# A change to a kernel

A Trainium2 kernel in raw Bass. Each change is traced through the code before it is run; then its result is given, and at the end why.

## The inputs

From the reference program:

~~~python
D_MODEL = 1024
BATCH = 1
SEQ = 2048
DEPTH = 1
CTX_LEN = 256
GRID_W = 64
W_LRU = D_MODEL // 2
W_POOL = D_MODEL // 4
W_CONF = D_MODEL // 4
W_MIX = W_LRU + W_POOL + W_CONF
LRU_HEADS = 8
LRU_HD = W_LRU // LRU_HEADS
LRU_CONV = 4
LRU_C = 8.0
POOL_WINDOWS = (2, 4, 8, 16)
POOL_GROUPS = len(POOL_WINDOWS)
POOL_GD = W_POOL // POOL_GROUPS
CONF_K = 31
IN_WIDTHS = (W_LRU, W_LRU, W_POOL, W_POOL, W_CONF, W_CONF, W_CONF)
N_IN = sum(IN_WIDTHS)
IN_SPLITS = tuple(int(v) for v in np.cumsum(IN_WIDTHS)[:-1])
EPS = 1e-6
LN_EPS = 1e-5
kernel_name = "hybrid_lru_pool_conformer_dit"
~~~

The reference program's inputs, by name, type and shape:

~~~text
x: float32 [1, 2048, 1024]
c: float32 [1, 1024]
ctx: float32 [1, 256, 1024]
c_ctx: float32 [1024]
w_mod: float32 [1, 1024, 3072]
b_mod: float32 [1, 3072]
g_pre: float32 [1, 1024]
w_in: float32 [1, 1024, 2304]
lru_conv_w: float32 [1, 4, 512]
lru_conv_b: float32 [1, 512]
lru_wa: float32 [1, 2, 8, 64, 64]
lru_ba: float32 [1, 2, 512]
lru_wx: float32 [1, 2, 8, 64, 64]
lru_bx: float32 [1, 2, 512]
lru_lambda: float32 [1, 2, 512]
pool_w: float32 [1, 4, 64, 64]
pool_scale: float32 [1, 256]
conf_dw: float32 [1, 31, 256]
conf_dw_b: float32 [1, 256]
conf_ln_g: float32 [1, 256]
conf_ln_b: float32 [1, 256]
conf_pw: float32 [1, 256, 256]
w_out: float32 [1, 1024, 1024]
g_post: float32 [1, 1024]
~~~

## The kernel

This version passes the check below. Parts that the changes do not touch are left out, as marked.

~~~python
import concourse.bass as bass
from concourse import mybir
from contextlib import ExitStack
P = 128
D = 1024
SEQ = 2048
CTX = 256
KD = D // P
CH = 512
NCH = SEQ // CH
TPC = CH // P
NT_IN = 18
V_LRU, G_LRU, V_POOL, G_POOL, V_CONF, GG_CONF, G_CONF = 0, 4, 8, 10, 12, 14, 16
N_LRU = 4
CONF_K = 31
HALO = CONF_K // 2
PH = 8
EPS = 1e-6
LN_EPS = 1e-5
PAR = {}
_n = 0
for _name, _w in (("c", 16), ("b_mod", 16), ("g_pre", 8), ("lru_ba", 8), ("lru_bx", 8), ("lam", 8),
# ... lines 23 to 26 left out
N_PAR = _n
ORDER = [0, 1, 12, 14, 13, 15, 2, 3, 8, 9, 4, 5, 6, 7, 10, 11, 16, 17]
UNITS = [(o, c) for c in range(NCH) for o in (0, 1)] + [(o, c) for o in range(2, NT_IN) for c in range(NCH)]
N_CU = N_LRU
def unit_of(tile, chunk):
    return N_CU + UNITS.index((ORDER.index(tile), chunk))
STEPS = N_LRU * (NCH + 1)
PIECES = ["ctx", 1, 0, NCH - 1, 2]
LAST_PIECE = [0, 3, 4, 4, 4]
LAST_USE = [0, 3, NCH, NCH, 3]
CONF_FIRST = 3
GATES_AFTER = [8 + 2 * min(q, CONF_FIRST) + 3 * max(q - CONF_FIRST, 0) for q in range(STEPS)]
CONF_JOBS = [(i, c) for i in (0, 1) for c in range(NCH)]
TAPS_IN_STEP = [13, 14, 17, 14, 13]
def tap_plan():
    taps = [(j, k) for j in range(len(CONF_JOBS)) for k in range(CONF_K)]
    plan = [[] for _ in range(STEPS)]
    for q in range(CONF_FIRST, STEPS):
        n = TAPS_IN_STEP[q % (NCH + 1)] if q + 1 < STEPS else len(taps)
        plan[q], taps = taps[:n], taps[n:]
    first = [min(q for q in range(STEPS) if (j, 0) in plan[q]) for j in range(len(CONF_JOBS))]
    last = [max(q for q in range(STEPS) if (j, CONF_K - 1) in plan[q]) for j in range(len(CONF_JOBS))]
    return plan, first, last
TAPS_BEHIND = 5
SIDE_BEHIND = ("mu", "pmm", "pw", "pool")
TAP_PLAN, JOB_FIRST, JOB_LAST = tap_plan()
JOB_LOAD = [CONF_FIRST - 1, CONF_FIRST] + [JOB_LAST[j - 2] + 1 for j in range(2, len(CONF_JOBS))]
assert all(l < f for l, f in zip(JOB_LOAD, JOB_FIRST))
def splits_before(q):
    t, s = divmod(q, NCH + 1)
    return (2 * NCH + 1) * t + (2 * s - 1 if s else 0)
def mixer_kernel(nc, x, ctx, par, w_mod, b_gate, g_post, w_in, gate_w, pool_w, conf_pw, w_out,
# ... lines 59 to 61 left out
    ACT = mybir.ActivationFunctionType
    ALU = mybir.AluOpType
    es = ExitStack()
    with es:
        base = (nc.sbuf_base + 31) // 32 * 32
        end = nc.sbuf_usable_end
        def at(name, shape, off, dt=f32):
            return nc.alloc_sbuf_tensor_at(name, shape, dt, offset=off)
        class Area:
            def __init__(self, off, limit):
                self.off, self.limit = off, limit
            def take(self, name, shape, dt=f32):
                t = at(name, shape, self.off, dt)
                n = 4
                for v in shape[1:]:
                    n *= v
                self.off += (n + 31) // 32 * 32
                assert self.off <= self.limit, (name, self.off, self.limit)
                return t
# ... lines 81 to 87 left out
        wraw = fixed.take("wraw", [P, KD, P])
# ... lines 89 to 108 left out
        sph = a3.take("sph", [P, 2, CH], f32r)
        spl = a3.take("spl", [P, 2, CH], f32r)
# ... lines 111 to 132 left out
        py = a4.take("py", [P, CH])
# ... lines 134 to 160 left out
        def col(i, n=1):
            return sml[:, i:i + n]
# ... lines 163 to 172 left out
        def par_col(name, i=0, n=1):
            return prm[:, PAR[name] + i:PAR[name] + i + n]
        bank = [es.enter_context(nc.psum_tensor(f"bank{i}", [P, CH], f32)) for i in range(8)]
# ... lines 176 to 183 left out
        def sem(name):
            return es.enter_context(nc.semaphore(name))
# ... lines 186 to 195 left out
        s_wr, s_whi, s_wlo = sem("w_raw_in"), sem("w_hi"), sem("w_lo")
# ... lines 197 to 200 left out
        s_sh, s_sl, s_pg, s_sig = sem("split_hi"), sem("split_lo"), sem("gates_done"), sem("sigmoids")
# ... lines 202 to 224 left out
        GROUPS = [("ctx", CTX // P)] + [(c, TPC) for c in range(NCH)]
        def tiles_before(g):
            return 0 if g == 0 else CTX // P + TPC * (g - 1)
        def group_cols(g):
            return (c3, c3 + CTX) if g == 0 else ((g - 1) * CH, g * CH)
        def rows(g, i, k0, k1):
            if g == 0:
                return cbuf[:, i, k0:k1, :]
            a = (g - 1) * CH + i * P
            return xg[:, k0:k1, a:a + P]
        def low_place(g, k):
            return hcl[:, k, :] if g == 0 else xTl[:, k, (g - 1) * CH:g * CH]
        def slices(ap):
            return ap.rearrange("p (k j) -> p k j", j=P)
        def early_w(t):
            if t < 2:
                return wh[:, t], wl[:, t]
            a = c3 + CTX + (t - 2) * P
            return xTh[:, :, a:a + P], ewl[:, t - 2]
        W_JOBS = [(t, early_w(t)) for t in range(4)] + [(ORDER[o], (wh[:, o % 2], wl[:, o % 2])) for o in range(2, NT_IN)]
        def w_slot_free(w):
            if w < 4:
                return 0
            o = w - 2 - 2
            return N_CU + max(n for n, (oo, c) in enumerate(UNITS) if oo == o) + 1
        def w_job_of(o):
            return o if o < 2 else o + 2
        def step_chunks(s):
            return (None, None) if s == 0 else (s - 1, NCH - s)
        def xc_piece(c):
            return xc[:, 0:CTX] if c is None or c == "ctx" else xc[:, CTX + c * CH:CTX + (c + 1) * CH]
        LN_JOBS = list(range(NCH))
        POOL_JOBS = [(i, c) for c in range(NCH) for i in (0, 1)]
        rest = [("unit", n) for n in range(GATES_AFTER[-1] + 1, len(UNITS))]
        TAIL, rest = rest[:-2], rest[-2:]
        side = [("wo", k) for k in range(KD)]
        side[3:3], side[6:6] = [("gmm", 0)], [("gmm", 1)]
        side += [("item", k) for k in range(KD)]
        for c in range(NCH + 1):
            now, before = c < NCH, c > 0
            steps = [("mu", c) if now else None, ("swish", c - 1) if before else None,
                     ("pmm", 2 * c - 1) if before else None, ("pool", 2 * c) if now else None,
                     rest.pop(0) if rest and now else None, ("var", c) if now else None, ("pw", c - 1) if before else None,
                     ("pool", 2 * c + 1) if now else None, ("pmm", 2 * c) if now else None,
                     rest.pop(0) if rest and now else None]
            if c == 1:
                TAIL.append(("gate", 0))
            for token in [token for token in steps if token]:
                TAIL.append(token)
                if c and side and token[0] in SIDE_BEHIND:
                    TAIL.append(side.pop(0))
        TAIL += side
        assert not rest
        ITEMS = [(c, k) for c in range(NCH) for k in range(KD)]
        TILES = [(c, i) for c in range(NCH) for i in range(TPC)]
        STAGE5 = []
        for n, (c, i) in enumerate(TILES):
            STAGE5.append(("tile", n))
            if c + 1 < NCH:
                STAGE5 += [("item", (c + 1) * KD + m) for m in range(3 * i, min(3 * i + 3, KD))]
        @block.sync
        def _(sp):
            sp.dma_start(prm[:], par).then_inc(s_par, 16)
            def load_rows(g):
                src = ctx if g == 0 else x[(g - 1) * CH:g * CH, :]
                for i in range(GROUPS[g][1]):
                    sp.dma_start(rows(g, i, 0, KD), src[i * P:(i + 1) * P, :].rearrange("p (k j) -> p k j", j=P)).then_inc(s_xin[g], 16)
            def load_pos(g):
                if g >= 2:
                    sp.wait_ge(s_pad, TPC * (g - 1))
                sp.dma_start(posr[:], pos_row[g - 1]).then_inc(s_pr, 16)
            def load_w(w):
                if w >= 1:
                    sp.wait_ge(s_wlo, w)
                sp.dma_start(wraw[:], w_in[W_JOBS[w][0]]).then_inc(s_wr, 16)
            def store_out(n):
                sp.wait_ge(s_of, n + 1)
                sp.dma_start(out[n * P:(n + 1) * P, :], tout[:, n % 2, :]).then_inc(s_out[n % 2], 16)
# ... lines 303 to 321 left out
            def store_u(U):
                sp.wait_ge(s_ev, U + 1)
                if U < N_CU:
                    dst, n = uc_dram[U], CTX
                else:
                    o, c = UNITS[U - N_CU]
                    dst, n = u_dram[ORDER[o], :, c * CH:(c + 1) * CH], CH
                sp.dma_start(dst, ustage[:, U % 2, 0:n]).then_inc(s_us[U % 2], 16)
# ... lines 330 to 339 left out
            def load_item(n):
                c, k = ITEMS[n]
                if n >= 3:
                    sp.wait_ge(s_zl, n - 2)
                if c == 0 and k == 4:
                    sp.wait_ge(s_pys, 32)
                if c == 0 and k == 6:
                    sp.wait_ge(s_lys, 32)
                sp.dma_start(yb[:, n % 3, :], y_dram[k, :, c * CH:(c + 1) * CH]).then_inc(s_yg[n % 3], 16)
                gt = (G_LRU + k) if k < 4 else (G_POOL + k - 4) if k < 6 else (G_CONF + k - 6)
                sp.dma_start(gb[:, n % 3, :], u_dram[gt, :, c * CH:(c + 1) * CH]).then_inc(s_yg[n % 3], 16)
            def load_wo(k):
                if k >= 2:
                    sp.wait_ge(s_wol, k - 1)
                sp.dma_start(wor[:, k % 2, :], w_out[k * P:(k + 1) * P, :]).then_inc(s_wor[k % 2], 16)
            for kind, n in TAIL:
                if kind == "gate":
                    sp.wait_ge(s_pu, N_CU + len(UNITS))
                    sp.wait_ge(s_wlo, len(W_JOBS))
                    sp.wait_ge(s_ys, 64 * N_LRU)
                    for b in range(2):
                        sp.wait_ge(s_us[b], 16 * (N_CU + len(UNITS)) // 2)
                    load_wo(0)
                    load_wo(1)
# ... lines 364 to 400 left out
            for b in range(2):
                sp.wait_ge(s_out[b], 16 * len(TILES) // 2)
        @block.gpsimd
        def _(pool):
            g = nc.gpsimd
            def round_hi(dst, src):
                return g.tensor_scalar(dst, src, 1.0, 1.0, ALU.mult, ALU.mult)
            g.memset(ident[:], 0.0).then_inc(s_id, 1)
# ... lines 409 to 411 left out
            def add_rows(gi):
                pool.wait_ge(s_xin[gi], 16 * TPC)
                pool.wait_ge(s_pr, 16 * gi)
                for i in range(TPC):
                    r = rows(gi, i, 0, KD // 2)
                    g.tensor_tensor(out=r, in0=r, in1=slices(posr[:, i, :]), op=ALU.add).then_inc(s_pad, 1)
            def hi_group(gi, ks=range(KD)):
                a, b = group_cols(gi)
                for k in ks:
                    idx = 8 * gi + k
                    pool.wait_ge(s_f, idx + 1)
                    if gi == NCH and k == 0:
                        pool.wait_ge(s_pu, N_CU)
                    round_hi(xTh[:, k, a:b], fbuf[:, idx % 4, 0:b - a]).then_inc(s_hh, 1)
            first, second = range(0, KD // 2), range(KD // 2, KD)
            add_rows(1)
# ... lines 428 to 440 left out
            def load_gate_w(t):
                if t:
                    pool.wait_ge(s_gwl, 2 * t)
                g.dma_start(gwr[:], gate_w[t]).then_inc(s_gw, 16)
            def load_v(p):
                t, j = divmod(p, NCH + 1)
                if p >= 2:
                    pool.wait_ge(s_cv, p - 1)
                c = PIECES[j]
                if c == "ctx":
                    pool.wait_ge(s_us[t % 2], 16 * (t // 2 + 1))
                    g.dma_start(vbuf[:, p % 2, 2:2 + CTX], uc_dram[t]).then_inc(s_v[p % 2], 16)
                else:
                    a, b = max(c * CH - 2, 0), min((c + 1) * CH + 1, SEQ)
                    U = unit_of(V_LRU + t, NCH - 1)
                    for back in (0, 1):
                        pool.wait_ge(s_us[(U - back) % 2], 16 * ((U - back) // 2 + 1))
                    off = a - (c * CH - 2)
                    g.dma_start(vbuf[:, p % 2, off:off + b - a], u_dram[V_LRU + t, :, a:b]).then_inc(s_v[p % 2], 16)
            def gate_w_hi(t):
                pool.wait_ge(s_gw, 16 * (t + 1))
                if t:
                    pool.wait_ge(s_pg, (NCH + 1) * t)
                else:
                    pool.wait_ge(s_gz, 2)
                for i, h in enumerate((slice(0, 64), slice(64, 128))):
                    round_hi(gwh[h, :, h], gwr[h]).then_inc(s_gwh, 1)
                    pool.wait_ge(s_gwh, 2 * t + i + 1)
            def split_hi(q):
                t, s = divmod(q, NCH + 1)
                pool.wait_ge(s_cv, (NCH + 1) * t + LAST_PIECE[s] + 1)
                if q:
                    pool.wait_ge(s_pg, q)
                f, b = step_chunks(s)
                if s == 0:
                    round_hi(sph[:, 0, 0:CTX], xc_piece(None)).then_inc(s_sh, 1)
                else:
                    round_hi(sph[:, 0, :], xc_piece(f)).then_inc(s_sh, 1)
                    round_hi(sph[:, 1, :], xc_piece(b)).then_inc(s_sh, 1)
            def gated_input(q):
                s = q % (NCH + 1)
                f, b = step_chunks(s)
                n = CTX if s == 0 else CH
                for d, c in enumerate((f, b)):
                    pool.wait_ge(s_sig, 4 * q + d + 3)
                    I = Ib[:, d, 0:n]
                    g.tensor_tensor(out=I, in0=I, in1=xc_piece(c), op=ALU.mult).then_inc(s_ix, 1)
            def add_y(q):
                t, s = divmod(q, NCH + 1)
                if s < 3:
                    return
                for d, c in enumerate(step_chunks(s)):
                    pool.wait_ge(s_st, 2 * q + d + 1)
                    yc = yrow[:, c * CH:(c + 1) * CH]
                    g.tensor_tensor(out=yc, in0=yc, in1=Qb[:, d, :], op=ALU.add).then_inc(s_ya, 1)
                pool.wait_ge(s_ya, 4 * t + 2 * (s - 3) + 2)
                for c in step_chunks(s):
                    g.dma_start(y_dram[t, :, c * CH:(c + 1) * CH], yrow[:, c * CH:(c + 1) * CH]).then_inc(s_ys, 16)
            def load_conf(j):
# ... lines 500 to 503 left out
                for tile in (V_CONF + i, GG_CONF + i):
                    U = unit_of(tile, min(c + 1, NCH - 1))
                    for back in (0, 1):
                        pool.wait_ge(s_us[(U - back) % 2], 16 * ((U - back) // 2 + 1))
                a, b = max(c * CH - HALO, 0), min((c + 1) * CH + HALO, SEQ)
                off = a - (c * CH - HALO)
                g.dma_start(cz[:, off:off + b - a], u_dram[V_CONF + i, :, a:b]).then_inc(s_cl[j % 2], 16)
                g.dma_start(cg[:, off:off + b - a], u_dram[GG_CONF + i, :, a:b]).then_inc(s_cl[j % 2], 16)
            def store_conf(j):
                i, c = CONF_JOBS[j]
                pool.wait_ge(s_ct, j + 1)
                g.dma_start(cv_dram[i, :, c * CH:(c + 1) * CH], cgb[:, j % 2, 0:CH]).then_inc(s_cst[j % 2], 16)
            load_gate_w(0)
            load_v(0)
            load_v(1)
            gate_w_hi(0)
            split_hi(0)
            load_v(2)
            load_v(3)
            for q in range(STEPS):
                t, s = divmod(q, NCH + 1)
                more = t + 1 < N_LRU
                here, after = (NCH + 1) * t, (NCH + 1) * (t + 1)
                if s == NCH and more:
                    gate_w_hi(t + 1)
                if s == 1:
                    load_v(here + 4)
                if q + 1 < STEPS:
                    split_hi(q + 1)
                if s == 2 and more:
                    load_gate_w(t + 1)
                    load_v(after)
                    load_v(after + 1)
                if s == NCH and more:
                    load_v(after + 2)
                gated_input(q)
                add_y(q)
                if s == NCH and more:
                    load_v(after + 3)
                for j in range(len(CONF_JOBS)):
                    if JOB_LOAD[j] == q:
                        load_conf(j)
                for j in range(len(CONF_JOBS)):
                    if JOB_LAST[j] == q:
                        store_conf(j)
            pool.wait_ge(s_ys, 64 * N_LRU)
            for b in range(2):
                pool.wait_ge(s_cst[b], 16 * len(CONF_JOBS) // 2)
            g.memset(pwr[:], 0.0).then_inc(s_twz, 1)
            g.memset(onesk[:], 1.0 / 256.0).then_inc(s_twz, 1)
# ... lines 554 to 557 left out
            pool.wait_ge(s_tw, 48)
            round_hi(pwh[:], pwr[:]).then_inc(s_twh, 1)
            round_hi(cwh[:], cwr[:]).then_inc(s_twh, 1)
            W2 = CH + 2 * PH
            def load_pool(n):
                i, c = POOL_JOBS[n]
                if n:
                    pool.wait_ge(s_pd, n)
                U = unit_of(V_POOL + i, NCH - 1)
                for back in (0, 1):
                    pool.wait_ge(s_us[(U - back) % 2], 16 * ((U - back) // 2 + 1))
                a, b = max(c * CH - PH, 0), min((c + 1) * CH + PH, SEQ)
                off = a - (c * CH - PH)
                if c == 0:
                    g.memset(pv[:, 0:PH], 0.0).then_inc(s_pool, 1)
                if c == NCH - 1:
                    g.memset(pv[:, PH + CH:], 0.0).then_inc(s_pool, 1)
                g.dma_start(pv[:, off:off + b - a], u_dram[V_POOL + i, :, a:b]).then_inc(s_pvi, 16)
            def load_ln(n):
                if n:
                    pool.wait_ge(s_zc, 2 * n)
                g.dma_start(la[:], cv_dram[:, :, n * CH:(n + 1) * CH].rearrange("i p n -> p i n")).then_inc(s_la, 16)
            def zero_waits(n):
                return sum((c == 0) + (c == NCH - 1) for i, c in POOL_JOBS[:n + 1])
            def pool_sums(n):
                pool.wait_ge(s_pool, zero_waits(n))
                pool.wait_ge(s_pvi, 16 * (n + 1))
                h = slice(64, 128)
                g.tensor_tensor(out=pa[:, 0:W2 - 1], in0=pv[:, 0:W2 - 1], in1=pv[:, 1:W2], op=ALU.add).then_inc(s_pa, 1)
                pool.wait_ge(s_pa, n // 2 + 1)
                g.tensor_tensor(out=pb[h, 0:W2 - 3], in0=pa[h, 0:W2 - 3], in1=pa[h, 2:W2 - 1], op=ALU.add).then_inc(s_psm, 1)
                pool.wait_ge(s_psm, n // 2 + 1)
            def pool_hi(n):
                pool.wait_ge(s_pd, n + 1)
                if n:
                    pool.wait_ge(s_pmm, n)
                round_hi(pdh[:], py[:]).then_inc(s_pdh, 1)
            def ln_hi(n):
                for m in range(2):
                    pool.wait_ge(s_lsi, 2 * n + m + 1)
                    if n and m == 0:
                        pool.wait_ge(s_lpw, 2 * n)
                    round_hi(lsh[:, m, :], lr[:, n % 2, m, :]).then_inc(s_lhi, 1)
            def z_hi(n):
                c, k = ITEMS[n]
                pool.wait_ge(s_z, n + 1)
                if c >= 2 and k == 0:
                    pool.wait_ge(s_om, TPC * (c - 1))
                round_hi(zh[:, c % 2, k, :], yb[:, n % 3, :]).then_inc(s_zh, 1)
            load_ln(0)
            load_pool(0)
            for kind, n in TAIL:
                if kind == "mu":
                    pool_sums(2 * n)
                    if n + 1 < NCH:
                        load_ln(n + 1)
                if kind == "pool":
                    pool_hi(n)
                    if n + 1 < len(POOL_JOBS):
                        load_pool(n + 1)
                if kind == "swish":
                    ln_hi(n)
# ... lines 620 to 633 left out
        def _(act):
# ... lines 635 to 640 left out
            def w_hi(w):
                act.wait_ge(s_wr, 16 * (w + 1))
                if w_slot_free(w):
                    act.wait_ge(s_pu, w_slot_free(w))
                if w in (2, 3):
                    act.wait_ge(s_mod, 8)
                a.activation(W_JOBS[w][1][0], wraw[:], ACT.Copy).then_inc(s_whi, 1)
            def squares(gi):
                for i in range(GROUPS[gi][1]):
                    T = tiles_before(gi) + i
                    if gi == 0:
                        if i == 0:
                            act.wait_ge(s_xin[0], 16 * (CTX // P))
                    else:
                        act.wait_ge(s_pad, TPC * (gi - 1) + i + 1)
# ... lines 656 to 664 left out
            def root(gi):
                act.wait_ge(s_ssum, gi + 1)
                n = GROUPS[gi][1]
                a.activation(rst[:, 0:n], ssq[:, 0:n], ACT.Sqrt, bias=epsc, scale=1.0 / D).then_inc(s_sd, 1)
            def modulate(gi, ks=range(KD)):
                n = GROUPS[gi][1] * P
                so = mo + (16 if gi == 0 else 0)
                for k in ks:
                    idx = 8 * gi + k
                    act.wait_ge(s_tp, idx + 1)
                    if idx >= 4:
                        act.wait_ge(s_hh, idx - 3)
                        act.wait_ge(s_hl, idx - 3)
                    a.activation(fbuf[:, idx % 4, 0:n], tp[idx % 4][:, 0:n], ACT.Identity,
                                 scale=col(so + k), bias=col(so + 8 + k)).then_inc(s_f, 1)
            def evac(U):
                act.wait_ge(s_pu, U + 1)
                if U >= 2:
                    act.wait_ge(s_us[U % 2], 16 * (U // 2))
                n = CTX if U < N_CU else CH
                a.activation(ustage[:, U % 2, 0:n], pu[U % 2][:, 0:n], ACT.Copy).then_inc(s_ev, 1)
            def sigmoids(q):
                t, s = divmod(q, NCH + 1)
                n = CTX if s == 0 else CH
                act.wait_ge(s_pg, q + 1)
                for d in range(2):
                    r = gr[q % 2][d][:, 0:n]
                    a.activation(r, r, ACT.Sigmoid, bias=par_col("lru_ba", 4 * d + t)).then_inc(s_sig, 1)
                for d in range(2):
                    if q:
                        act.wait_ge(s_st, 2 * (q - 1) + d + 1)
                    a.activation(Ib[:, d, 0:n], gi_[d][:, 0:n], ACT.Sigmoid,
                                 bias=par_col("lru_bx", 4 * d + t)).then_inc(s_sig, 1)
            def decays(q):
                t, s = divmod(q, NCH + 1)
                n = CTX if s == 0 else CH
                for d in range(2):
                    kc = 4 * d + t
                    act.wait_ge(s_sig, 4 * q + d + 1)
                    if s == 0 and t or s == 4:
                        act.wait_ge(s_ya, 4 * t if s == 0 else 4 * t + 2)
                    r = gr[q % 2][d][:, 0:n]
                    a.activation(Ab[:, d, 0:n], r, ACT.Exp, scale=kn[:, kc:kc + 1]).then_inc(s_aq, 1)
                    a.activation(Qb[:, d, 0:n], r, ACT.Exp, scale=k2[:, kc:kc + 1]).then_inc(s_aq, 1)
                    a.activation(r, r, ACT.Tanh, scale=kp[:, kc:kc + 1]).then_inc(s_exp, 1)
            def roots(q):
                s = q % (NCH + 1)
                n = CTX if s == 0 else CH
                for d in range(2):
                    act.wait_ge(s_m2, 2 * q + d + 1)
                    r = gr[q % 2][d][:, 0:n]
                    a.activation(r, r, ACT.Sqrt).then_inc(s_rt, 1)
            def conf_sigmoid(j):
                i, c = CONF_JOBS[j]
                lo = HALO if c == 0 else 0
                hi = CH + HALO if c == NCH - 1 else CH + 2 * HALO
                act.wait_ge(s_cl[j % 2], 32 * (j // 2 + 1))
                cg = cgb[:, j % 2, :]
                a.activation(cg[:, lo:hi], cg[:, lo:hi], ACT.Sigmoid).then_inc(s_cgs, 1)
# ... lines 724 to 754 left out
            def unit_side(n):
                if n % 4 == 0 and n // 4 + 3 < len(W_JOBS):
                    w_hi(n // 4 + 3)
                evac(N_CU + n)
# ... lines 759 to 777 left out
            def pool_evac(m):
                i, c = POOL_JOBS[m]
                act.wait_ge(s_pmm, m + 1)
                if m:
                    act.wait_ge(s_pys, 16 * m)
                a.activation(pyo[:], pmb[m % 2][:], ACT.Copy, scale=par_col("pool_scale", i)).then_inc(s_pye, 1)
            def ln_squares(m):
                for i in range(2):
                    act.wait_ge(s_zc, 2 * m + i + 1)
                    if m and i == 0:
                        act.wait_ge(s_var, m)
                    a.activation(lq[:, i, :], lr[:, m % 2, i, :], ACT.Square).then_inc(s_lsq, 1)
            def ln_root(m):
                act.wait_ge(s_var, m + 1)
                if m:
                    act.wait_ge(s_lzn, 2 * m)
                a.activation(lsd[:], lvar[:], ACT.Sqrt, bias=lnepsc).then_inc(s_lsd, 1)
            def ln_swish(m):
                for i in range(2):
                    act.wait_ge(s_lzn, 2 * m + i + 1)
                    z = lr[:, m % 2, i, :]
                    a.activation(z, z, ACT.Silu, scale=par_col("ln_g", i),
                                 bias=par_col("ln_b", i)).then_inc(s_lsi, 1)
            def conf_evac(m):
                for i in range(2):
                    act.wait_ge(s_lpw, 2 * m + i + 1)
                    if m and i == 0:
                        act.wait_ge(s_lys, 32 * m)
                    a.activation(ly[:, i, :], lpo[i][:], ACT.Copy).then_inc(s_lye, 1)
            def out_weights_hi(k):
                act.wait_ge(s_wor[k % 2], 16 * (k // 2 + 1))
                if k == 0:
                    act.wait_ge(s_pu, N_CU + len(UNITS))
                a.activation(woh[:, k, :], wor[:, k % 2, :], ACT.Copy).then_inc(s_woh, 1)
            def gate_silu(m):
                act.wait_ge(s_yg[m % 3], 32 * (m // 3 + 1))
                a.activation(gb[:, m % 3, :], gb[:, m % 3, :], ACT.Silu).then_inc(s_sg, 1)
# ... lines 815 to 847 left out
        def _(dve):
            v = nc.vector
            chain = [0]
            def link(ins):
                chain[0] += 1
                ins.then_inc(s_dve, 1)
                dve.wait_ge(s_dve, chain[0])
            def stt(out, in0, sc, in1, op0, op1):
                return v.scalar_tensor_tensor(out=out, in0=in0, scalar=sc, in1=in1, op0=op0, op1=op1)
# ... lines 857 to 872 left out
            link(v.tensor_scalar(k2, sr, -16.0, None, ALU.mult))
            v.tensor_scalar(kn, sr, -8.0, None, ALU.mult).then_inc(s_kl, 1)
            def w_lo(w):
                dve.wait_ge(s_whi, w + 1)
                h, l = W_JOBS[w][1]
                v.tensor_tensor(out=l, in0=wraw[:], in1=h.bitcast(f32), op=ALU.subtract).then_inc(s_wlo, 1)
            def add_cols(gi):
                dve.wait_ge(s_xin[gi], 16 * TPC)
                dve.wait_ge(s_posc, 16)
                for i in range(TPC):
                    r = rows(gi, i, KD // 2, KD)
                    v.tensor_tensor(out=r, in0=r, in1=slices(posc[:]), op=ALU.add).then_inc(s_pcd, 1)
            def normalise(gi):
                n = GROUPS[gi][1]
                dve.wait_ge(s_sq, tiles_before(gi) + n)
                v.tensor_tensor(out=ssq[:, 0:n], in0=sq2[:, 0:2 * n:2], in1=sq2[:, 1:2 * n:2], op=ALU.add).then_inc(s_ssum, 1)
                dve.wait_ge(s_sd, gi + 1)
                link(v.reciprocal(rst[:, 4:4 + n], rst[:, 0:n]))
                for i in range(n):
                    r = rows(gi, i, 0, KD)
                    ins = v.tensor_scalar(r, r, rst[:, 4 + i:5 + i], None, ALU.mult)
                ins.then_inc(s_xh, 1)
            def lo_group(gi, ks=range(KD)):
                a, b = group_cols(gi)
                for k in ks:
                    idx = 8 * gi + k
                    dve.wait_ge(s_hh, idx + 1)
                    v.tensor_tensor(out=low_place(gi, k), in0=fbuf[:, idx % 4, 0:b - a],
                                    in1=xTh[:, k, a:b].bitcast(f32), op=ALU.subtract).then_inc(s_hl, 1)
            def mod_rows(blocks):
                for m in blocks:
                    dve.wait_ge(s_mod, 2 * m + 2)
                    v.tensor_copy(mrow[:, m * CH:(m + 1) * CH], bank[4 + m][0:2, :]).then_inc(s_mrow, 1)
            def scales():
                dve.wait_ge(s_modT, 4)
                m = bank[0][:, 0:32].rearrange("p (m s) -> p s m", s=2)
                for s, off in ((0, mo), (1, mo + 16)):
                    link(stt(col(off, 8), m[:, s, 8:16], 1.0, par_col("b_mod", 8, 8), ALU.add, ALU.add))
                    link(v.tensor_tensor(out=col(off, 8), in0=col(off, 8), in1=par_col("g_pre", 0, 8), op=ALU.mult))
                    link(v.tensor_tensor(out=col(off + 8, 8), in0=m[:, s, 0:8], in1=par_col("b_mod", 0, 8), op=ALU.add))
                v.memset(carry, 0.0).then_inc(s_sc, 1)
            first, second = range(0, KD // 2), range(KD // 2, KD)
            w_lo(0)
            normalise(0)
            w_lo(1)
            mod_rows((0, 1))
            add_cols(1)
# ... lines 920 to 922 left out
            lo_group(0)
            w_lo(2)
            lo_group(1, first)
            add_cols(2)
            lo_group(1, second)
            w_lo(3)
            normalise(2)
            add_cols(3)
            for gi in range(2, NCH + 1):
                lo_group(gi, first)
                if gi < NCH:
                    normalise(gi + 1)
                if gi + 2 <= NCH:
                    add_cols(gi + 2)
                lo_group(gi, second)
            w_lo(4)
            def gate_w_lo(t):
                for i, h in enumerate((slice(0, 64), slice(64, 128))):
                    dve.wait_ge(s_gwh, 2 * t + i + 1)
                    v.tensor_tensor(out=gwl[h, :, h], in0=gwr[h], in1=gwh[h, :, h].bitcast(f32),
                                    op=ALU.subtract).then_inc(s_gwl, 1)
            def conv(p):
                t, j = divmod(p, NCH + 1)
                c = PIECES[j]
                n = CTX if c == "ctx" else CH
                dst = xc_piece(c)
                vb = vbuf[:, p % 2, :]
                if c in ("ctx", 0):
                    link(v.memset(vb[:, 0:2], 0.0))
                if c in ("ctx", NCH - 1):
                    link(v.memset(vb[:, 2 + n:3 + n], 0.0))
                dve.wait_ge(s_v[p % 2], 16 * (p // 2 + 1))
                if t:
                    dve.wait_ge(s_ix, 2 * ((NCH + 1) * (t - 1) + LAST_USE[j] + 1))
                w = [par_col("conv_w", 4 * t + i) for i in range(4)]
                link(v.tensor_scalar(dst, vb[:, 0:n], w[0], par_col("conv_b", t), ALU.mult, ALU.add))
                link(stt(dst, vb[:, 1:1 + n], w[1], dst, ALU.mult, ALU.add))
                link(stt(dst, vb[:, 2:2 + n], w[2], dst, ALU.mult, ALU.add))
                stt(dst, vb[:, 3:3 + n], w[3], dst, ALU.mult, ALU.add).then_inc(s_cv, 1)
                dve.wait_ge(s_cv, p + 1)
            def split_lo(q):
                s = q % (NCH + 1)
                f, b = step_chunks(s)
                for d, c in enumerate((f,) if s == 0 else (f, b)):
                    n = CTX if s == 0 else CH
                    dve.wait_ge(s_sh, splits_before(q) + d + 1)
                    v.tensor_tensor(out=spl[:, d, 0:n], in0=xc_piece(c), in1=sph[:, d, 0:n].bitcast(f32),
                                    op=ALU.subtract).then_inc(s_sl, 1)
            def one_minus_a2(q):
                n = CTX if q % (NCH + 1) == 0 else CH
                for d in range(2):
                    dve.wait_ge(s_exp, 2 * q + d + 1)
                    r = gr[q % 2][d][:, 0:n]
                    stt(r, Qb[:, d, 0:n], 1.0, r, ALU.add, ALU.mult).then_inc(s_m2, 1)
            def scans(q):
                t, s = divmod(q, NCH + 1)
                n = CTX if s == 0 else CH
                for d, c in enumerate(step_chunks(s)):
                    dve.wait_ge(s_rt, 2 * q + d + 1)
                    dve.wait_ge(s_ix, 2 * q + d + 1)
                    I = Ib[:, d, 0:n]
                    link(v.tensor_tensor(out=I, in0=I, in1=gr[q % 2][d][:, 0:n], op=ALU.mult))
                    if s in (1, 2):
                        if t:
                            dve.wait_ge(s_ys, 64 * t)
                        o = yrow[:, c * CH:(c + 1) * CH]
                    else:
                        o = Qb[:, d, 0:n]
                    A, B, O = Ab[:, d, 0:n], I, o
                    if d:
                        A, B, O = A[:, ::-1], B[:, ::-1], o[:, ::-1]
                    ins = v.tensor_tensor_scan(out=O, data0=A, data1=B, initial=0.0 if s == 0 else carry[:, d:d + 1],
                                               op0=ALU.mult, op1=ALU.add)
                    if s == NCH:
                        ins.then_inc(s_st, 1)
                    else:
                        link(ins)
                        last = o[:, 0:1] if d else o[:, n - 1:n]
                        v.tensor_copy(carry[:, d:d + 1], last).then_inc(s_st, 1)
                        dve.wait_ge(s_st, 2 * q + d + 1)
            def glu(j):
                i, c = CONF_JOBS[j]
                lo = HALO if c == 0 else 0
                hi = CH + HALO if c == NCH - 1 else CH + 2 * HALO
                dve.wait_ge(s_cgs, j + 1)
                cz, cg = czb[:, j % 2, :], cgb[:, j % 2, :]
                link(v.tensor_tensor(out=cz[:, lo:hi], in0=cz[:, lo:hi], in1=cg[:, lo:hi], op=ALU.mult))
                if c == 0:
                    link(v.memset(cz[:, 0:HALO], 0.0))
                if c == NCH - 1:
                    link(v.memset(cz[:, CH + HALO:], 0.0))
            def tap(j, k):
                if k == 0:
                    glu(j)
                i, c = CONF_JOBS[j]
                cz, acc = czb[:, j % 2, :], cgb[:, j % 2, 0:CH]
                w = par_col("conf_dw", CONF_K * i + k)
                if k == 0:
                    link(v.tensor_scalar(acc, cz[:, 0:CH], w, par_col("conf_dw_b", i), ALU.mult, ALU.add))
                elif k < CONF_K - 1:
                    link(stt(acc, cz[:, k:k + CH], w, acc, ALU.mult, ALU.add))
                else:
                    stt(acc, cz[:, k:k + CH], w, acc, ALU.mult, ALU.add).then_inc(s_ct, 1)
            conv(0)
            gate_w_lo(0)
            split_lo(0)
            conv(1)
            done_w = 5
            for q in range(STEPS):
                t, s = divmod(q, NCH + 1)
                here, after = (NCH + 1) * t, (NCH + 1) * (t + 1)
                if s == NCH and t + 1 < N_LRU:
                    gate_w_lo(t + 1)
                if s == 0:
                    conv(here + 2)
                    conv(here + 3)
                if s == 1:
                    conv(here + 4)
                if q + 1 < STEPS:
                    split_lo(q + 1)
                behind = min(TAPS_BEHIND, len(TAP_PLAN[q]))
                ahead = len(TAP_PLAN[q]) - behind
                for j, k in TAP_PLAN[q][:ahead]:
                    tap(j, k)
                one_minus_a2(q)
                for j, k in TAP_PLAN[q][ahead:]:
                    tap(j, k)
                scans(q)
                upto = GATES_AFTER[q + 1] if q + 1 < STEPS else GATES_AFTER[-1] + 1
                while done_w < len(W_JOBS) and 4 * (done_w - 3) < upto:
                    w_lo(done_w)
                    done_w += 1
                if s == NCH - 1 and t + 1 < N_LRU:
                    conv(after)
                if s == NCH and t + 1 < N_LRU:
                    conv(after + 1)
            dve.wait_ge(s_twh, 2)
            v.tensor_tensor(out=pwl[:], in0=pwr[:], in1=pwh[:].bitcast(f32), op=ALU.subtract).then_inc(s_twl, 1)
            v.tensor_tensor(out=cwl[:], in0=cwr[:], in1=cwh[:].bitcast(f32), op=ALU.subtract).then_inc(s_twl, 1)
            def pool_diff(n):
                i, c = POOL_JOBS[n]
# ... lines 1064 to 1077 left out
                for h, w, src in ((slice(0, 64), w_lo_, pa), (slice(64, 128), w_hi_, pb)):
# ... lines 1079 to 1082 left out
                    if c == NCH - 1:
                        link(v.tensor_tensor(out=src[h, o + CH - 8:o + CH], in0=src[h, o + CH - 8:o + CH],
                                             in1=prm[h, PAR["pool_edge"] + 16 * i + 8:PAR["pool_edge"] + 16 * i + 16], op=ALU.mult))
                    ins = stt(py[h, :], src[h, o:o + CH], 1.0 / w, pv[h, PH:PH + CH], ALU.mult, ALU.subtract)
                ins.then_inc(s_pd, 1)
                dve.wait_ge(s_pdh, n + 1)
                v.tensor_tensor(out=pdl[:], in0=py[:], in1=pdh[:].bitcast(f32), op=ALU.subtract).then_inc(s_pdl, 1)
            def ln_centre(n):
                dve.wait_ge(s_mu, n + 1)
                for i in range(2):
                    v.tensor_tensor(out=lr[:, n % 2, i, :], in0=la[:, i, :], in1=lmu[:], op=ALU.subtract).then_inc(s_zc, 1)
            def ln_norm(n):
                dve.wait_ge(s_lsd, n + 1)
                link(v.reciprocal(lsd[:], lsd[:]))
                for i in range(2):
                    z = lr[:, n % 2, i, :]
                    v.tensor_tensor(out=z, in0=z, in1=lsd[:], op=ALU.mult).then_inc(s_lzn, 1)
            def ln_lo(n):
                for i in range(2):
                    dve.wait_ge(s_lhi, 2 * n + i + 1)
                    v.tensor_tensor(out=lsl[:, i, :], in0=lr[:, n % 2, i, :], in1=lsh[:, i, :].bitcast(f32),
                                    op=ALU.subtract).then_inc(s_llo, 1)
            def out_weights_lo(k):
                dve.wait_ge(s_woh, k + 1)
                v.tensor_tensor(out=wol[:, k, :], in0=wor[:, k % 2, :], in1=woh[:, k, :].bitcast(f32),
                                op=ALU.subtract).then_inc(s_wol, 1)
            def z_item(n):
                c, k = ITEMS[n]
                dve.wait_ge(s_sg, n + 1)
                z = yb[:, n % 3, :]
                v.tensor_tensor(out=z, in0=z, in1=gb[:, n % 3, :], op=ALU.mult).then_inc(s_z, 1)
                if n == 0:
                    dve.wait_ge(s_gmm, 2)
                dve.wait_ge(s_zh, n + 1)
                v.tensor_tensor(out=zl[:, c % 2, k, :], in0=z, in1=zh[:, c % 2, k, :].bitcast(f32),
                                op=ALU.subtract).then_inc(s_zl, 1)
            for kind, n in TAIL:
                if kind == "pool":
                    pool_diff(n)
                if kind == "mu":
                    ln_centre(n)
                if kind == "var":
                    ln_norm(n)
                if kind == "swish":
                    ln_lo(n)
                if kind == "unit" and n % 4 == 0 and done_w < len(W_JOBS):
                    w_lo(done_w)
                    done_w += 1
                if kind == "gate":
                    for b in range(2):
                        dve.wait_ge(s_us[b], 16 * (N_CU + len(UNITS)) // 2)
                    v.tensor_copy(crep[:], cs[:, 0:16:2].unsqueeze(2).to_broadcast([P, KD, P])).then_inc(s_cr, 1)
                if kind == "wo":
                    out_weights_lo(n)
                if kind == "item":
                    z_item(n)
            dve.wait_ge(s_gpo, 32)
# ... lines 1140 to 1163 left out
        def _(pe):
            mm = nc.tensor.matmul
            def mm3(out, wh_, wl_, xh_, xl_, first, last):
                mm(out, wh_, xh_, start=first, stop=False)
                mm(out, wh_, xl_, start=False, stop=False)
                return mm(out, wl_, xh_, start=False, stop=last)
# ... lines 1170 to 1183 left out
            def transposes(gi, ks=range(KD)):
                pe.wait_ge(s_xh, gi + 1)
                if gi == 0:
                    pe.wait_ge(s_id, 2)
                for k in ks:
                    idx = 8 * gi + k
                    if idx >= 4:
                        pe.wait_ge(s_f, idx - 3)
                    for i in range(GROUPS[gi][1]):
                        ins = nc.tensor.transpose(tp[idx % 4][:, i * P:(i + 1) * P],
                                                  rows(gi, i, k, k + 1)[:, 0, :], ident[:])
                    ins.then_inc(s_tp, 1)
            def project(U, h, l, xh, xl, n):
                if U >= 2:
                    pe.wait_ge(s_ev, U - 1)
                for k in range(KD):
                    ins = mm3(pu[U % 2][:, 0:n], h[:, k, :], l[:, k, :], xh[:, k], xl[:, k], k == 0, k == KD - 1)
                ins.then_inc(s_pu, 1)
            def unit(n):
                o, c = UNITS[n]
                w = w_job_of(o)
                pe.wait_ge(s_wlo, w + 1)
                pe.wait_ge(s_hl, 8 * (c + 2))
                cols = slice(c * CH, (c + 1) * CH)
                project(N_CU + n, wh[:, o % 2], wl[:, o % 2], xTh[:, :, cols], xTl[:, :, cols], CH)
            def gates(q):
                t, s = divmod(q, NCH + 1)
                n = CTX if s == 0 else CH
                if s == 0:
                    pe.wait_ge(s_gwl, 2 * t + 2)
                pe.wait_ge(s_sl, splits_before(q + 1))
                if q:
                    pe.wait_ge(s_sig, 4 * q)
# ... lines 1217 to 1228 left out
            for U in range(N_CU):
                pe.wait_ge(s_wlo, U + 1)
                h, l = early_w(U)
                project(U, h, l, xTh[:, :, c3:c3 + CTX], hcl[:], CTX)
# ... lines 1233 to 1248 left out
            for kind, n in TAIL:
                if kind == "unit":
                    unit(n)
                if kind == "mu":
# ... lines 1253 to 1256 left out
                    else:
                        pe.wait_ge(s_st, 2 * STEPS)
                    for i in range(2):
                        ins = mm(lmu[:], onesk[:], la[:, i, :], start=(i == 0), stop=(i == 1))
# ... lines 1261 to 1285 left out
                if kind == "gmm":
                    pe.wait_ge(s_cr, 1)
                    pe.wait_ge(s_wg, 64)
                    pe.wait_ge(s_ev, N_CU + len(UNITS))
                    for k in range(KD):
                        ins = mm(gob[n][:], crep[:, k, :], wg[:, k, n * CH:(n + 1) * CH], start=(k == 0), stop=(k == KD - 1))
                    ins.then_inc(s_gmm, 1)
            pe.wait_ge(s_wol, KD)
            pe.wait_ge(s_ev, N_CU + len(UNITS))
            pe.wait_ge(s_lye, 2 * NCH)
            pe.wait_ge(s_pye, 2 * NCH)
# ... lines 1297 to 1307 left out
def position_tables():
    import numpy as np
    q = D // 4
    omega = (np.float32(1.0) / (np.float32(10000.0) ** (np.arange(q, dtype=np.float32) / np.float32(q)))).astype(np.float32)
    def enc(p):
        ang = p.astype(np.float32)[:, None] * omega[None, :]
        return np.concatenate([np.sin(ang), np.cos(ang)], axis=-1).astype(np.float32)
    row = enc(np.arange(SEQ) // 64).reshape(NCH, TPC, P, D // 2).transpose(0, 2, 1, 3)
    return np.ascontiguousarray(row), enc(np.arange(P) % 64)
def pool_edges():
    import numpy as np
    e = np.ones((P, 2, 2, PH), np.float32)
    for i, h, w in ((0, 0, 2), (0, 1, 4), (1, 0, 8), (1, 1, 16)):
        for t in range(PH):
            e[64 * h:64 * h + 64, i, 0, t] = w / min(w, t + w // 2)
            back = PH - t
            e[64 * h:64 * h + 64, i, 1, t] = w / min(w, back + w // 2)
    return e.reshape(P, 32)
def kernel(**inputs):
# ... lines 1327 to 1331 left out
    def cols(v):
        return v.reshape(-1, P).T
# ... lines 1334 to 1356 left out
    for name, v in arrays.items():
        v = np.ascontiguousarray(v)
        feed[f"in_{name}"] = v
        args.append(nc.dram_tensor(f"in_{name}", v.shape, mb.dt.from_np(v.dtype), kind="ExternalInput").ap())
    for name, shape in (("u", (NT_IN, P, SEQ)), ("uc", (N_LRU, P, CTX)), ("cv", (2, P, SEQ)), ("y", (KD, P, SEQ))):
        args.append(nc.dram_tensor(f"scratch_{name}", shape, f32, kind="Internal").ap())
    args.append(nc.dram_tensor("out_0", (SEQ, D), f32, kind="ExternalOutput").ap())
# ... lines 1364 to 1367 left out
~~~

## The check

Each version is built for the chip and then run in the instruction-level simulator with its race detector on. The run must end, and the outputs must be finite and agree with the reference within bounds. A version can fail by a data race, a semaphore race, a deadlock, NaN or inf, wrong values, a read of memory that it has not written, or a refusal by the build. The simulator fills memory that was never written with NaN and refuses most reads of bytes that still belong to an earlier tile.

## Change 1, to the kernel above

~~~diff
--- before.py
+++ after.py
@@ -35,9 +35,9 @@
 LAST_PIECE = [0, 3, 4, 4, 4]
 LAST_USE = [0, 3, NCH, NCH, 3]
 CONF_FIRST = 3
-GATES_AFTER = [8 + 2 * min(q, CONF_FIRST) + 3 * max(q - CONF_FIRST, 0) for q in range(STEPS)]
+GATES_AFTER = [8 + 2 * min(q, CONF_FIRST) + 13 * max(q - CONF_FIRST, 0) // 5 for q in range(STEPS)]
 CONF_JOBS = [(i, c) for i in (0, 1) for c in range(NCH)]
-TAPS_IN_STEP = [13, 14, 17, 14, 13]
+TAPS_IN_STEP = [13, 14, 18, 16, 13]
 def tap_plan():
     taps = [(j, k) for j in range(len(CONF_JOBS)) for k in range(CONF_K)]
     plan = [[] for _ in range(STEPS)]
@@ -256,22 +256,21 @@
         LN_JOBS = list(range(NCH))
         POOL_JOBS = [(i, c) for c in range(NCH) for i in (0, 1)]
         rest = [("unit", n) for n in range(GATES_AFTER[-1] + 1, len(UNITS))]
-        TAIL, rest = rest[:-2], rest[-2:]
-        side = [("wo", k) for k in range(KD)]
-        side[3:3], side[6:6] = [("gmm", 0)], [("gmm", 1)]
+        TAIL, rest = rest[:-8], rest[-8:]
+        side = [("gate", 0)] + [("wo", k) for k in range(KD)]
+        side[4:4], side[7:7] = [("gmm", 0)], [("gmm", 1)]
         side += [("item", k) for k in range(KD)]
         for c in range(NCH + 1):
             now, before = c < NCH, c > 0
             steps = [("mu", c) if now else None, ("swish", c - 1) if before else None,
-                     ("pmm", 2 * c - 1) if before else None, ("pool", 2 * c) if now else None,
+                     ("pmm", 2 * c - 1) if before else None, rest.pop(0) if rest and now else None,
+                     ("pool", 2 * c) if now else None,
                      rest.pop(0) if rest and now else None, ("var", c) if now else None, ("pw", c - 1) if before else None,
                      ("pool", 2 * c + 1) if now else None, ("pmm", 2 * c) if now else None,
                      rest.pop(0) if rest and now else None]
-            if c == 1:
-                TAIL.append(("gate", 0))
             for token in [token for token in steps if token]:
                 TAIL.append(token)
-                if c and side and token[0] in SIDE_BEHIND:
+                if ("unit", len(UNITS) - 1) in TAIL and side and token[0] in SIDE_BEHIND:
                     TAIL.append(side.pop(0))
         TAIL += side
         assert not rest
@@ -466,17 +465,19 @@
                 for i, h in enumerate((slice(0, 64), slice(64, 128))):
                     round_hi(gwh[h, :, h], gwr[h]).then_inc(s_gwh, 1)
                     pool.wait_ge(s_gwh, 2 * t + i + 1)
-            def split_hi(q):
+            def split(q):
                 t, s = divmod(q, NCH + 1)
                 pool.wait_ge(s_cv, (NCH + 1) * t + LAST_PIECE[s] + 1)
                 if q:
                     pool.wait_ge(s_pg, q)
-                f, b = step_chunks(s)
-                if s == 0:
-                    round_hi(sph[:, 0, 0:CTX], xc_piece(None)).then_inc(s_sh, 1)
-                else:
-                    round_hi(sph[:, 0, :], xc_piece(f)).then_inc(s_sh, 1)
-                    round_hi(sph[:, 1, :], xc_piece(b)).then_inc(s_sh, 1)
+                n = CTX if s == 0 else CH
+                pieces = step_chunks(s)[0:1] if s == 0 else step_chunks(s)
+                for d, c in enumerate(pieces):
+                    round_hi(sph[:, d, 0:n], xc_piece(c)).then_inc(s_sh, 1)
+                for d, c in enumerate(pieces):
+                    pool.wait_ge(s_sh, splits_before(q) + d + 1)
+                    g.tensor_tensor(out=spl[:, d, 0:n], in0=xc_piece(c), in1=sph[:, d, 0:n].bitcast(f32),
+                                    op=ALU.subtract).then_inc(s_sl, 1)
             def gated_input(q):
                 s = q % (NCH + 1)
                 f, b = step_chunks(s)
@@ -513,13 +514,19 @@
                 i, c = CONF_JOBS[j]
                 pool.wait_ge(s_ct, j + 1)
                 g.dma_start(cv_dram[i, :, c * CH:(c + 1) * CH], cgb[:, j % 2, 0:CH]).then_inc(s_cst[j % 2], 16)
+            def w_lo(w):
+                pool.wait_ge(s_whi, w + 1)
+                h, l = W_JOBS[w][1]
+                g.tensor_tensor(out=l, in0=wraw[:], in1=h.bitcast(f32), op=ALU.subtract).then_inc(s_wlo, 1)
             load_gate_w(0)
             load_v(0)
+            w_lo(4)
             load_v(1)
             gate_w_hi(0)
-            split_hi(0)
+            split(0)
             load_v(2)
             load_v(3)
+            done_w = 5
             for q in range(STEPS):
                 t, s = divmod(q, NCH + 1)
                 more = t + 1 < N_LRU
@@ -529,14 +536,19 @@
                 if s == 1:
                     load_v(here + 4)
                 if q + 1 < STEPS:
-                    split_hi(q + 1)
+                    split(q + 1)
                 if s == 2 and more:
                     load_gate_w(t + 1)
                     load_v(after)
-                    load_v(after + 1)
                 if s == NCH and more:
                     load_v(after + 2)
                 gated_input(q)
+                upto = GATES_AFTER[q + 1] if q + 1 < STEPS else GATES_AFTER[-1] + 1
+                while done_w < len(W_JOBS) and 4 * (done_w - 3) < upto:
+                    w_lo(done_w)
+                    done_w += 1
+                if s == 3 and more:
+                    load_v(after + 1)
                 add_y(q)
                 if s == NCH and more:
                     load_v(after + 3)
@@ -607,6 +619,9 @@
             load_ln(0)
             load_pool(0)
             for kind, n in TAIL:
+                if kind == "unit" and n % 4 == 0 and done_w < len(W_JOBS):
+                    w_lo(done_w)
+                    done_w += 1
                 if kind == "mu":
                     pool_sums(2 * n)
                     if n + 1 < NCH:
@@ -935,7 +950,6 @@
                 if gi + 2 <= NCH:
                     add_cols(gi + 2)
                 lo_group(gi, second)
-            w_lo(4)
             def gate_w_lo(t):
                 for i, h in enumerate((slice(0, 64), slice(64, 128))):
                     dve.wait_ge(s_gwh, 2 * t + i + 1)
@@ -960,14 +974,6 @@
                 link(stt(dst, vb[:, 2:2 + n], w[2], dst, ALU.mult, ALU.add))
                 stt(dst, vb[:, 3:3 + n], w[3], dst, ALU.mult, ALU.add).then_inc(s_cv, 1)
                 dve.wait_ge(s_cv, p + 1)
-            def split_lo(q):
-                s = q % (NCH + 1)
-                f, b = step_chunks(s)
-                for d, c in enumerate((f,) if s == 0 else (f, b)):
-                    n = CTX if s == 0 else CH
-                    dve.wait_ge(s_sh, splits_before(q) + d + 1)
-                    v.tensor_tensor(out=spl[:, d, 0:n], in0=xc_piece(c), in1=sph[:, d, 0:n].bitcast(f32),
-                                    op=ALU.subtract).then_inc(s_sl, 1)
             def one_minus_a2(q):
                 n = CTX if q % (NCH + 1) == 0 else CH
                 for d in range(2):
@@ -1025,9 +1031,7 @@
                     stt(acc, cz[:, k:k + CH], w, acc, ALU.mult, ALU.add).then_inc(s_ct, 1)
             conv(0)
             gate_w_lo(0)
-            split_lo(0)
             conv(1)
-            done_w = 5
             for q in range(STEPS):
                 t, s = divmod(q, NCH + 1)
                 here, after = (NCH + 1) * t, (NCH + 1) * (t + 1)
@@ -1038,8 +1042,6 @@
                     conv(here + 3)
                 if s == 1:
                     conv(here + 4)
-                if q + 1 < STEPS:
-                    split_lo(q + 1)
                 behind = min(TAPS_BEHIND, len(TAP_PLAN[q]))
                 ahead = len(TAP_PLAN[q]) - behind
                 for j, k in TAP_PLAN[q][:ahead]:
@@ -1048,10 +1050,6 @@
                 for j, k in TAP_PLAN[q][ahead:]:
                     tap(j, k)
                 scans(q)
-                upto = GATES_AFTER[q + 1] if q + 1 < STEPS else GATES_AFTER[-1] + 1
-                while done_w < len(W_JOBS) and 4 * (done_w - 3) < upto:
-                    w_lo(done_w)
-                    done_w += 1
                 if s == NCH - 1 and t + 1 < N_LRU:
                     conv(after)
                 if s == NCH and t + 1 < N_LRU:
@@ -1125,9 +1123,6 @@
                     ln_norm(n)
                 if kind == "swish":
                     ln_lo(n)
-                if kind == "unit" and n % 4 == 0 and done_w < len(W_JOBS):
-                    w_lo(done_w)
-                    done_w += 1
                 if kind == "gate":
                     for b in range(2):
                         dve.wait_ge(s_us[b], 16 * (N_CU + len(UNITS)) // 2)
~~~

### Trace

**Step 1. Inventory.**
- Constants: `GATES_AFTER` slope falls from 3 to 13/5; `TAPS_IN_STEP` becomes 13, 14, 18, 16, 13.
- TAIL: 8 units held back instead of 2, a third unit slot per chunk, `("gate", 0)` heads `side`, and side tokens start behind the last unit.
- gpsimd: `split` writes `sph` and `spl` (`s_sh`, `s_sl`). `w_lo(4)` and later write `wl` (`s_wlo`). `load_v(after + 1)` moves from s == 2 to s == 3, behind `gated_input`.
- vector: `split_lo` and `w_lo` from 4 on are removed.

**Step 2. Gate positions.** `13 * max(q-3,0) // 5` groups as (13m)//5. Values are 8, 10, 12, 14, 16, 19, 21, 24, 27, 29, …, with q = 19 giving 14 + 208//5 = 55. They rise strictly, so no two gates share a unit. UNITS has 8 + 64 = 72 entries.

**Step 3. Tap plan asserts.** Running totals from q = 3: 16, 29, 42, 56, 74, 90, 103, 116, 130, 148, 164, 177, 190, 204, 222, 238, 248. JOB_LAST is 5, 7, 9, 11, 13, 15, 17, 19. JOB_FIRST is 3, 5, 7, 9, 11, 13, 15, 17. JOB_LOAD is 2, 3, 6, 8, 10, 12, 14, 16. Every load is below its first, so the assert holds. The `cz`/`cgb` slot j % 2 is reloaded one step after the job's last tap; part of `load_conf` is left out.

**Step 4. TAIL.** `rest` is 56..71; 56..63 lead, and 64..71 are popped 3, 3, 2 over c = 0, 1, 2, so `assert not rest` holds. Unit 71 lands in c = 2 before `var`. The first side token, gate, follows `pw` 1. `side[4:4]` and `side[7:7]` give gate, wo0, wo1, wo2, gmm0, wo3, wo4, gmm1, the former order with the gate in front.

**Step 5. Can a tail buffer meet a live unit?** `gmm` waits `s_ev >= N_CU + len(UNITS)`, `out_weights_hi(0)` waits all of `s_pu`, SP's gate waits `s_pu`, `s_wlo`, `s_us`, and DVE's `crep` copy waits `s_us`. These are the accesses that visibly need finished units, and they stay guarded. The area layout for `lr[:, 1]`, `ly` and `pyo` is left out, so it decides nothing here.

**Step 6. `split` on gpsimd.** Operands are SBUF only, so the ban on GpSimd in PSUM does not bite. The low subtraction reads `sph` just written by the same queue. The Trainium skill warns that successive Pool instructions do not synchronise the cores; here `pool.wait_ge(s_sh, splits_before(q) + d + 1)` stands between. Counts: q = 0 needs 1; q = 1 needs 2 and 3; q = 2 needs 4 and 5; q = 5 needs 10, with `splits_before(5)` = 9 = 1 + 8. q = 19 gives base 3·9 + 7 = 34 and ends at 36. `s_sl` totals the same, as PE's `splits_before(q + 1)` expects.

**Step 7. Overwrites around `split`.** `spl` is rewritten after `s_pg >= q`, so gates(q-1) has read it. Could `conv` overwrite `xc` while the Pool subtraction still reads it, now that DVE order no longer helps? `conv` waits `s_ix`; `gated_input(q)` waits `s_sig`; sigmoids wait `s_pg >= q + 1`; PE waits `s_sl >= splits_before(q + 1)`. The subtraction has therefore completed. With LAST_USE = 0, 3, 4, 4, 3 and step pairs (0,3), (1,2), (2,1), (3,0), that covers each piece's last split.

**Step 8. `s_wlo` from two engines.** DVE gives increments 0..3, Pool the rest. Can Pool's arrive before DVE's fourth? Pool's `w_lo(4)` waits `s_whi >= 5`; `w_hi(4)` waits `s_wr >= 80`; `load_w(4)` waits `s_wlo >= 4`. The increments are causally ordered, so no wait can be met by the wrong one. `wl` slot reuse passes through `w_hi`'s `s_pu` wait: w = 4 needs 4 + 6 + 1 = 11.

**Step 9. Does `w_lo(4)` stall Pool for ever?** It needs unit 6, which needs `s_hl >= 40`. The row groups precede this point on Pool. `load_v(1)` needs tile 0's last chunk, also unit 6, in any case. DVE's `conv(0)` only needs `load_v(0)`, already issued. Closed.

**Step 10. Loop `w_lo`.** Job w serves units from 4(w-2) and is issued at the first q with 4(w-3) < GATES_AFTER[q+1]. Examples: w = 5 at q = 0, w = 6 at q = 2, w = 7 at q = 4 (16 < 19), w = 9 at q = 7 (24 < 27), w = 16 at q = 18 (52 < 55). For w = 7, unit 20 is needed before gates(6); Pool at q = 4 depends only on gates(4). In general GATES_AFTER[q] <= 4(w-3), below the first unit needing w, so no cycle runs through PE.

**Step 11. `w_lo` before `add_y`.** ACT `decays` at s == 4 waits `s_ya >= 4 * t + 2`, from `add_y` of the previous step, now behind `w_lo`. If `w_hi(w)` sat after `decays(q + 1)` on ACT, this would be a cycle. ACT's interleaving is left out. The bound `upto` admits only jobs whose `w_hi` belongs to a unit below GATES_AFTER[q + 1], ahead of gates(q + 1), on which `sigmoids(q + 1)` waits. No cycle is shown; a residual risk remains.

**Step 12. `load_v` move.** At t = 1 `load_v(11)` needs tile 2 chunk 3, unit 27, U = 31. GATES_AFTER[7] = 24 and [8] = 27. It now runs at q = 8 after `gated_input(8)`; weights 8 were split at q = 5 and job 9 at q = 7, so PE, ACT and SP can reach unit 27. DVE needs it in `conv(11)` at the end of q = 9. It waits `s_cv >= 10`, met by `conv(9)` at q = 6. `load_v(12)` at q = 9 needs `s_cv >= 11`, from `conv(10)` at the end of q = 8. Closed.

**Step 13. `load_conf` against Pool's own `w_lo`.** Job 0 at q = 2 needs unit 13 with weights 5, split at q = 0. Job 1 at q = 3 needs unit 14, same weights. Job 4 at q = 10 needs unit 21, weights 7, done at q = 4. None waits for a later Pool instruction.

**Step 14. Tail `w_lo`.** `done_w` leaves the loop at 17. Units 56, 60, 64 give w = 17, 18, 19, which ACT's `n // 4 + 3` matches; unit 68 needs w = 19. Pool at unit 64 has passed mu 0, where `load_ln(1)` needs `s_zc >= 2` from DVE, fed by PE's mu 0. `w_hi(19)` needs unit 63, earlier in TAIL. No loop.

**Step 15. Weighing.** No certain fault appears. The riskiest new access is Pool's read of `xc` and write of `spl`, closed by `pe.wait_ge(s_sl, splits_before(q + 1))` and the `s_ix` chain, and by the `s_sh` wait inside `split`. What remains is a stall through the unseen ACT order, possible but not indicated. The forecast is a pass.

Verdict before the run: it passes the check (chance of passing: 82 in 100).

### Result

The version passed the check.

## Why change 1 passed

A near version deadlocked:

~~~text
DeadlockException: Deadlock detected!
simulate(): machine quiescent with 8 timeline(s) still parked — deadlock:
  Core 0: PL waits for SP, SP waits for PL.
  Core 0: PL is stuck at I-889 (EventSemaphore, just before kernel.py:458): u_stored1 (Sem142) is 240 and must be >= 256. SP I-239 (DMACopy, kernel.py:328) would add 16, but comes 1 instruction after I-237, where SP is stuck; 22 more instructions would add to it.
  Core 0: SP is stuck at I-237 (DMACopy, kernel.py:298): w_lo (Sem138) is 9 and must be >= 10. PL I-896 (TensorTensor, kernel.py:520) would add 1, but comes 4 instructions after I-889, where PL is stuck; 10 more instructions would add to it.
[cut]
~~~

From that version to this one:

~~~diff
--- before.py
+++ after.py
@@ -271,5 +271,5 @@
             for token in [token for token in steps if token]:
                 TAIL.append(token)
-                if not rest and side and token[0] in SIDE_BEHIND:
+                if ("unit", len(UNITS) - 1) in TAIL and side and token[0] in SIDE_BEHIND:
                     TAIL.append(side.pop(0))
         TAIL += side
@@ -541,5 +541,4 @@
                     load_gate_w(t + 1)
                     load_v(after)
-                    load_v(after + 1)
                 if s == NCH and more:
                     load_v(after + 2)
@@ -549,4 +548,6 @@
                     w_lo(done_w)
                     done_w += 1
+                if s == 3 and more:
+                    load_v(after + 1)
                 add_y(q)
                 if s == NCH and more:
~~~

The easiest place to break was Pool's queue, which now carries `w_lo` as well as the waiting loads. `load_v(11)` waits for U = 31 (tile 2, chunk 3), that is `s_us[1]` >= 256.

In the near version it ran at q = 7 (s == 2), ahead of the `w_lo` loop. `w_lo(9)` needs 24 < `upto`. At q = 6 `upto` is 24, which fails; at q = 7 it is 27. So `w_lo(9)` sat behind that load. SP's queue had `load_w(10)`, waiting for `s_wlo` >= 10, ahead of the missing store. The message shows both halves: `u_stored1` at 240 needing 256, and `w_lo` at 9 needing 10, with Pool's I-896 behind I-889.

Here `if s == 3 and more:` with `load_v(after + 1)` stands after the `while done_w` loop, at q = 8. By then `w_lo(9)` (q = 7) and `w_lo(10)` (28 < 29, q = 8) have been issued, so SP can pass `load_w(10)` and reach the store. The deciding rule, from the code and the message: an in-order queue must not wait on another queue whose own earlier wait needs a later instruction of the first.

The `kernel arguments` and SP's interleaving are left out; the message supplies the order.

On a chip. No chip run of this version is shown, and a pass in the simulator leaves that open.

The trace in hindsight. The forecast was right. Step 12 decided it: it places `load_v(11)` at q = 8 after job 9 at q = 7, though it does not name SP's `load_w(10)` as the link.

Step 10 is false in one example: "w = 16 at q = 18 (52 < 55)". `GATES_AFTER[18]` is 14 + 195//5 = 53, and 52 < 53, so it is issued at q = 17.

Step 11 rested on ACT's left-out order; step 13 generalised from three jobs. The pass settles both stall doubts in the simulator. Step 3 leans on the partly omitted `load_conf`, and step 5 on an unseen area layout; the pass shows no race there in the simulator.

To carry over. When work moves onto a queue that also waits for other engines' stores, check for each such wait whether the storing queue first waits for a moved instruction issued later, using the exact step at which the schedule's inequality admits it.
